# A change to a kernel

A Trainium2 kernel in Tile for eight cores. Each change is traced through the code before it is run; then its result is given, and at the end why.

## The inputs

From the reference program:

~~~python
D_MODEL = 1024
BATCH = 1
SEQ = 512
DEPTH = 2
CHUNK = 64
Q_BLOCK = 128
HEAD_DIM = 64
N_HEADS_DIFF = 4
DIFF_V_DIM = 2 * HEAD_DIM
N_HEADS_SB = 8
N_HEADS_FOX = 8
W_DIFF = N_HEADS_DIFF * DIFF_V_DIM
W_SB = N_HEADS_SB * HEAD_DIM
W_FOX = N_HEADS_FOX * HEAD_DIM
D_MIX = W_DIFF + W_SB + W_FOX
ROT_DIM = HEAD_DIM // 4
ROPE_THETA = 500000.0
NORM_EPS = 1e-6
IN_SPLITS = [W_DIFF, W_DIFF, W_DIFF, W_DIFF,
             W_SB, W_SB, W_SB, W_SB,
             W_FOX, W_FOX, W_FOX, W_FOX,
             N_HEADS_FOX]
D_IN = sum(IN_SPLITS)
kernel_name = "hybrid_diff_stickbreak_fox_block"
_drawn_inputs = setup_float32
def setup_float32(seed: int = 0) -> dict:
    key = jax.random.key(0)
    ks = jax.random.split(key, 8)
    x = jax.random.normal(ks[0], (BATCH, SEQ, D_MODEL), jnp.float32)
    w_in = jax.random.normal(ks[1], (DEPTH, D_MODEL, D_IN), jnp.float32) * D_MODEL ** -0.5
    forget_bias = jax.random.uniform(ks[2], (DEPTH, N_HEADS_FOX), jnp.float32, minval=1.0, maxval=4.0)
    diff_lambda = 0.1 * jax.random.normal(ks[3], (DEPTH, 4, HEAD_DIM), jnp.float32)
    diff_subln = 1.0 + 0.02 * jax.random.normal(ks[4], (DEPTH, DIFF_V_DIM), jnp.float32)
    w_out = jax.random.normal(ks[5], (DEPTH, D_MIX, D_MODEL), jnp.float32) * D_MIX ** -0.5
    pre_norm = 1.0 + 0.02 * jax.random.normal(ks[6], (DEPTH, D_MODEL), jnp.float32)
    post_norm = 1.0 + 0.02 * jax.random.normal(ks[7], (DEPTH, D_MODEL), jnp.float32)
    return {"x": x, "w_in": w_in, "forget_bias": forget_bias, "diff_lambda": diff_lambda,
            "diff_subln": diff_subln, "w_out": w_out, "pre_norm": pre_norm, "post_norm": post_norm}
def setup_float32(seed=0):
    import zlib
    import numpy as np
    out = dict(_drawn_inputs(seed))
    spreads = {}
    factors = {'diff_subln': 10.127}
    for name, (base, spread) in spreads.items():
        noise = np.random.default_rng([zlib.crc32(name.encode()), seed]).standard_normal(out[name].shape)
        drawn = base * np.exp(spread * noise) if base else spread * noise
        out[name] = __import__('jax').numpy.asarray(drawn.astype(out[name].dtype))
    for name, factor in factors.items():
        out[name] = (out[name] * factor).astype(out[name].dtype)
    return out
def setup_inputs():
    return {k: jnp.asarray(v).astype(jnp.bfloat16) for k, v in setup_float32(0).items()}
~~~

## The kernel

This version passes the check below.

~~~python
import math
from contextlib import ExitStack
import ml_dtypes
import numpy as np
import concourse.bass as bass
from concourse import mybir
from concourse.replica_groups import get_cc_xor_peer_info
AF = mybir.ActivationFunctionType
OP = mybir.AluOpType
BF = mybir.dt.bfloat16
F32 = mybir.dt.float32
X = mybir.AxisListType.X
G8 = [list(range(8))]
EPS = 1e-6
NEG = -1e30
BIG = 1e18
def input_shard_spec():
    return {}
def _bank(parts):
    off, o = {}, 0
    for name, a in parts:
        off[name] = (o, a.shape[1])
        o += a.shape[1]
    return off, np.concatenate([a for _, a in parts], axis=1).astype(ml_dtypes.bfloat16)
def _consts():
    p = np.arange(128)[:, None]
    f = np.arange(128)[None, :]
    masks = [
        ("cmask", np.where(f > p, NEG, 0.0)),
        ("dmask", np.where((p < 64) & (f[:, 64:] >= 64), NEG, 0.0)),
        ("smask", np.where(p >= f, NEG, 0.0)),
        ("ltri", np.where(p >= f, -1.0, 0.0)),
        ("tri", np.where(p <= f, 1.0, 0.0)),
    ]
    inv = 500000.0 ** (-np.arange(0, 16, 2, dtype=np.float64) / 16)
    ang = np.arange(512)[None, :] * inv[:, None]
    rope = np.zeros((2, 16, 2, 512))
    for b, s in ((0, 0.125), (1, 1.0)):
        for d in (0, 8):
            rope[b, d:d + 8, 0] = np.cos(ang) * s
            rope[b, d:d + 8, 1] = np.sin(ang) * (-s if d == 0 else s)
    return _bank(masks) + (rope.astype(ml_dtypes.bfloat16),)
def kernel(tc, ins, outs):
    nc = tc.nc
    x, w_in, w_out = ins["x"][0], ins["w_in"], ins["w_out"]
    out = outs[0][0]
    COFF, cdata, rdata = _consts()
    cdram = nc.inline_tensor(cdata, name="cbank")
    roped = nc.inline_tensor(rdata.reshape(32, 1024), name="ropebank")
    eyed = nc.inline_tensor(np.eye(128).astype(ml_dtypes.bfloat16), name="eyebank")
    pp = np.arange(128)
    paird = nc.inline_tensor(np.where(pp[:, None] % 64 == pp[None, :] % 64, 1.0 / 1024, 0.0).astype(np.float32),
                             name="pairbank")
    comp = np.zeros((8, 128, 2), np.float32)
    for r in range(8):
        comp[r, :, 0] = 1.0 if r % 2 == 0 else 0.0
        comp[r, :, 1] = 0.0 if r % 2 == 0 else -1.0
    compd = nc.inline_tensor(comp, name="compbank")
    nc.scalar.preload_act_table_set("natural_log_exp_and_others")
    with ExitStack() as es:
        cp = es.enter_context(tc.sbuf_pool(name="const", bufs=1))
        wp = es.enter_context(tc.sbuf_pool(name="w", bufs=1))
        ap_ = es.enter_context(tc.sbuf_pool(name="act", bufs=1))
        wk = es.enter_context(tc.sbuf_pool(name="work", bufs=1))
        sm = es.enter_context(tc.sbuf_pool(name="small", bufs=4))
        pR = es.enter_context(tc.psum_pool(name="pR", bufs=2))
        pS = es.enter_context(tc.psum_pool(name="pS", bufs=3))
        pZ = es.enter_context(tc.psum_pool(name="pZ", bufs=3))
        def rbank():
            return pR.tile([128, 512], F32, name="r")
        def sbank():
            return pS.tile([128, 512], F32, name="s")
        def zbank():
            return pZ.tile([128, 512], F32, name="z")
        gains = [cp.tile([128, 2, 512], BF, name=f"gain{i}") for i in range(2)]
        gpre = [gains[0][:, l, :] for l in range(2)]
        gpost = [gains[1][:, l, :] for l in range(2)]
        def by_half(ap):
            return ap.rearrange("o (h c) -> h o c", h=2).to_broadcast([2, 64, 512])
        cb = cp.tile([128, cdata.shape[1]], BF, name="cb")
        triones = cp.tile([128, 512], BF, name="triones")
        pairf = cp.tile([128, 128], F32, name="pairf")
        ident = cp.tile([128, 128], BF, name="ident")
        pid = nc.sync.partition_id()
        rope = cp.tile([128, 2, 512], BF, name="rope")
        gath = [cp.tile([128, 8, 256], BF, name=f"gath{i}") for i in range(2)]
        warmt = cp.tile([128, 512], BF, name="warmt")
        nc.gpsimd.memset(warmt[:], 0.0)
        nc.gpsimd.memset(rope[:, 1, :], 0.0)
        nc.gpsimd.memset(rope[0:64, 0, :], 0.125)
        nc.gpsimd.memset(rope[64:128, 0, :], 1.0)
        xo = cp.tile([128, 512], BF, name="xo")
        nc.sync.dma_start(out=xo[:], in_=x[bass.ds(pid * 64, 64), :].rearrange("t (h c) -> h t c", h=2))
        nc.scalar.dma_start(out=pairf[:], in_=paird[:, :])
        nc.scalar.dma_start(out=ident[:], in_=eyed[:, :])
        nc.sync.dma_start(out=gpre[0], in_=by_half(ins["pre_norm"][0:1, :]))
        lv = cp.tile([128, 2, 4, 64], BF, name="lv")
        nc.gpsimd.dma_start(
            out=lv[:].rearrange("p a b c -> p (a b c)"),
            in_=ins["diff_lambda"].rearrange("(o a) b c -> o (a b c)", o=1).to_broadcast([128, 512]))
        queue = []
        depths = [4]
        def ld(dst, src):
            depth = depths[0]
            d = nc.sync.dma_start(out=dst, in_=src)
            queue.append(d)
            if len(queue) > depth:
                tc.add_manual_dep(d.ins, queue[-1 - depth].ins.name,
                                  mybir.DependencyInfo(mybir.DependencyClass.Sync, mybir.DependencyReason.DATA),
                                  reason="keep the queue short")
        def C(name, a=0, b=None):
            o, n = COFF[name]
            return cb[:, o + a:o + (n if b is None else b)]
        W = []
        for l in range(2):
            W.append(dict(
                qk=[wp.tile([128, 8, 128], BF, name=f"wqk{l}{i}") for i in range(4)],
                v=wp.tile([128, 8, 257], BF, name=f"wv{l}"),
                ga=wp.tile([128, 8, 512], BF, name=f"wga{l}"),
                o=wp.tile([128, 12, 1024], BF, name=f"wo{l}"),
            ))
        def wr(l):
            return w_in[l].rearrange("(k p) n -> p k n", p=128)
        qbase = [(0, 512), (2048, 2560), (4096, 4608), (3584, 5632)]
        def load_T(l, T):
            for half in range(2):
                ld(W[l]["qk"][T][:, :, 64 * half:64 * half + 64], wr(l)[:, :, bass.ds(pid * 64 + qbase[T][half], 64)])
        def load_ff(l):
            with nc.allow_non_contiguous_dma(reason="one forget column"):
                ld(W[l]["v"][:, :, 256:257], wr(l)[:, :, bass.ds(pid + 6144, 1)])
        def load_v(l):
            v, s = W[l]["v"], wr(l)
            ld(v[:, :, 0:64], s[:, :, bass.ds(pid * 64 + 3072, 64)])
            ld(v[:, :, 128:256], s[:, :, bass.ds((pid // 2) * 128 + 1024, 128)])
            ld(v[:, :, 64:128], s[:, :, bass.ds(pid * 64 + 5120, 64)])
        def load_ga(l):
            for i in range(4):
                ld(W[l]["ga"][:, 2 * i:2 * i + 2, :], wr(l)[:, 2 * i:2 * i + 2, 1536:2048])
        def load_wo(l, held=0):
            for m in range(4):
                for i in range(2):
                    r0 = 512 + 512 * i + 128 * m
                    ld(W[l]["o"][64 * i:64 * i + 64, 4 + 2 * m:6 + 2 * m, :],
                       w_out[l, r0:r0 + 128, :].rearrange("(k p) n -> p k n", p=64))
            for m in range(4 - held):
                load_wo_row(l, m)
        def load_wo_row(l, m):
            ld(W[l]["o"][:, m, :], w_out[l, 128 * m:128 * m + 128, :])
        fb = cp.tile([128, 2], BF, name="fb")
        subl = cp.tile([128, 2], BF, name="subl")
        cmp_ = cp.tile([128, 2], F32, name="cmp")
        load_T(0, 0)
        load_T(0, 1)
        for b in range(2):
            nc.sync.dma_start(out=rope[64 * b:64 * b + 16, :, :],
                              in_=roped[16 * b:16 * b + 16, :].rearrange("p (a c) -> p a c", a=2))
        with nc.allow_non_contiguous_dma(reason="small columns"):
            nc.sync.dma_start(out=cmp_[:], in_=compd[bass.ds(pid, 1), :, :].rearrange("o p c -> (o p) c"))
            nc.sync.dma_start(out=subl[:], in_=ins["diff_subln"].rearrange("l p -> p l"))
            nc.sync.dma_start(out=fb[:], in_=ins["forget_bias"][:, bass.ds(pid, 1)].rearrange("l o -> o l")
                              .to_broadcast([128, 2]))
        n0 = len(queue)
        depths[0] = 5
        load_T(0, 2)
        ld(cb[:], cdram[:, :])
        load_ff(0)
        load_v(0)
        behind_gather = queue[n0:]
        ld(triones[:, 0:128], cdram[:, COFF["tri"][0]:COFF["tri"][0] + 128])
        load_T(0, 3)
        load_ga(0)
        ld(gpre[1], by_half(ins["pre_norm"][1:2, :]))
        for l in range(2):
            ld(gpost[l], by_half(ins["post_norm"][l:l + 1, :]))
        load_wo(0)
        behind_gather = [behind_gather]
        QS, KS = [ap_.tile([64, 512], BF, name=n) for n in ("QS", "KS")]
        QD, KD = [ap_.tile([128, 512], BF, name=n)[64:128, :] for n in ("QD", "KD")]
        QF, KF = [ap_.tile([64, 512], BF, name=n) for n in ("QF", "KF")]
        V = ap_.tile([128, 4, 256], BF, name="V")
        negone = cp.tile([128, 128], BF, name="negone")
        mean = cp.tile([128, 128], BF, name="mean")
        nc.gpsimd.memset(negone[:], -1.0)
        nc.gpsimd.memset(triones[:, 128:512], 1.0)
        nc.gpsimd.memset(mean[:], 1.0 / 128)
        epst = cp.tile([128, 1], F32, name="epst")
        nc.vector.memset(epst[:], EPS)
        tiny = cp.tile([128, 1], F32, name="tiny")
        nc.vector.memset(tiny[:], 2.0 ** -64)
        ln64 = cp.tile([128, 1], F32, name="ln64")
        nc.vector.memset(ln64[:], -64 * math.log(2.0))
        onet = cp.tile([128, 1], F32, name="onet")
        nc.vector.memset(onet[:], 1.0)
        lam = cp.tile([128, 2], F32, name="lam")
        coef = cp.tile([128, 2], F32, name="coef")
        sublf = cp.tile([128, 2], F32, name="sublf")
        lprod = cp.tile([128, 2, 2, 64], F32, name="lprod")
        lsum = cp.tile([128, 4], F32, name="lsum")
        lexp = cp.tile([128, 2, 2], F32, name="lexp")
        def small_setup():
            nc.vector.tensor_mul(lprod[:], lv[:, :, 0::2, :], lv[:, :, 1::2, :])
            nc.vector.tensor_reduce(lsum[:], lprod[:].rearrange("p a b c -> p (a b) c"), X, OP.add)
            nc.scalar.activation(lexp[:].rearrange("p a b -> p (a b)"), lsum[:], AF.Exp)
            nc.vector.tensor_sub(lam[:].unsqueeze(2), lexp[:, :, 0:1], lexp[:, :, 1:2])
            for l in range(2):
                li = 0.8 - 0.6 * math.exp(-0.3 * l)
                nc.vector.tensor_scalar(lam[:, l:l + 1], lam[:, l:l + 1], li, None, OP.add)
                nc.vector.tensor_scalar(coef[:, l:l + 1], lam[:, l:l + 1], cmp_[:, 1:2], cmp_[:, 0:1], OP.mult, OP.add)
                nc.vector.tensor_scalar(sublf[:, l:l + 1], subl[:, l:l + 1], 1.0 - li, None, OP.mult)
        xg = cp.tile([128, 512], F32, name="xg")
        def rsqrt_of(src, bias=None):
            lg = sm.tile([128, 1], F32, name="lg")
            nc.scalar.activation(lg[:], src, AF.Ln, bias=epst[:] if bias is None else bias)
            rs = sm.tile([128, 1], F32, name="rs")
            nc.scalar.activation(rs[:], lg[:], AF.Exp, scale=-0.5)
            return rs
        st = [cp.tile([128, 3, 4], F32, name=f"st{l}") for l in range(2)]
        nc.vector.memset(st[0][:, 1:3, 3:4], 0.0)
        def send_h(l, rs):
            h = wk.tile([128, 512], BF, name="h")
            slots = (2, 2, 4)
            hown = [wk.tile([128, n, 64], BF, name=f"hown{i}") for i, n in enumerate(slots)]
            hT = [ap_.tile([128, n, 512], BF, name=f"hT{l}{i}") for i, n in enumerate(slots)]
            halves = [slice(256 * i, 256 * i + 256) for i in range(2)]
            if l == 1:
                for s in halves:
                    nc.vector.scalar_tensor_tensor(hp[:, s], ygg[:, s], r1[:], xg[:, s], OP.mult, OP.add)
            banks = [rbank(), rbank(), sbank()]
            pts = [b[:].bitcast(BF) for b in banks]
            for i, s in enumerate(halves):
                if l == 0:
                    nc.vector.scalar_tensor_tensor(h[:, s], xo[:, s], rs[:], gpre[l][:, s], OP.mult, OP.mult)
                elif i == 0:
                    nc.scalar.activation(h[:, s], hp[:, s], AF.Copy, scale=rs[:])
                else:
                    nc.vector.tensor_scalar(h[:, s], hp[:, s], rs[:], None, OP.mult)
                for c in range(2):
                    c0 = 256 * i + 128 * c
                    dst = pts[c][:, 0:128] if i == 0 else pts[2][:, 128 * c:128 * c + 128]
                    nc.tensor.transpose(dst, h[:, c0:c0 + 128], ident[:])
            for i in range(2):
                nc.scalar.copy(hown[i][:].rearrange("p h t -> p (h t)"), pts[i][:, 0:128])
            last = nc.vector.tensor_copy(hown[2][:].rearrange("p k t -> p (k t)"), pts[2][:, 0:256])
            for d in behind_gather[l]:
                tc.add_manual_dep(d.ins, last.ins.name,
                                  mybir.DependencyInfo(mybir.DependencyClass.Sync, mybir.DependencyReason.DATA),
                                  reason="keep the gather's way free")
            if l == 0:
                small_setup()
            else:
                nc.vector.scalar_tensor_tensor(xn[:], yg[:], r1[:], xo[:], OP.mult, OP.add)
            wps = sbank() if l == 0 else None
            for _ in range(4 if l == 0 else 0):
                nc.tensor.matmul(wps[:], lhsT=warmt[:, 0:128], rhs=warmt[:], start=True, stop=True)
            with tc.collective(replica_groups=G8, shared_outs=[t[:] for t in hT], sems=3) as cc:
                inc = [cc.remote_dma_broadcast_einops(hT[i][:], hown[i][:], remote_sem=cc.sems[i],
                                                      repeat="R p k t -> S p k (R t)") for i in range(3)]
                for i in range(3):
                    cc.wait_inc(cc.sems[i], inc[i], acquire=[hT[i][:]])
            order = [(0, 0, 0), (4, 0, 1), (1, 1, 0), (5, 1, 1), (2, 2, 0), (6, 2, 1), (3, 2, 2), (7, 2, 3)]
            return order, hT, hown
        by_hand = es.enter_context(ExitStack())
        by_hand.enter_context(tc.manual_schedule(engines={mybir.EngineType.PE, mybir.EngineType.Activation,
                                                          mybir.EngineType.DVE, mybir.EngineType.Pool}))
        wps = rbank()
        for _ in range(4):
            nc.tensor.matmul(wps[:], lhsT=warmt[:, 0:128], rhs=warmt[:], start=True, stop=True)
        junk = wk.tile([128, 512], BF, name="junk")
        nc.scalar.activation(junk[:], xo[:], AF.Square, accum_out=st[0][:, 0, 3:4])
        ps0 = rbank()
        nc.tensor.matmul(ps0[:, 0:1], lhsT=pairf[:], rhs=st[0][:, 0, 3:4], start=True, stop=True)
        for _ in range(3):
            nc.tensor.matmul(wps[:], lhsT=warmt[:, 0:128], rhs=warmt[:], start=True, stop=True)
        rs = rsqrt_of(ps0[:, 0:1])
        xcur = xo
        zloc = [(0, 0), (1, 0), (2, 0), (2, 256)]
        zw = [512, 384, 384]
        sloc = [(2, 256), (2, 0), (1, 0), (0, 0)]
        poff = [0, 128, 384, 768]
        for l in range(2):
            w = W[l]
            order, hT, hown = send_h(l, rs)
            def mm_h(ps_ap, T, oi):
                k, i, s = order[oi]
                return nc.tensor.matmul(ps_ap, lhsT=w["qk"][T][:, k, :], rhs=hT[i][:, s, :], start=(oi == 0),
                                        stop=(oi == 7))
            class Silu:
                def __init__(self, ps, n, tag, scale=None):
                    self.ps, self.scale = ps, scale
                    self.e = wk.tile([128, n], F32, name=f"ge{tag}")
                    self.out = wk.tile([128, n], BF if scale is None else F32, name=f"sg{tag}")
                    self.parts = [slice(0, n)]
                    for s_ in self.parts:
                        nc.scalar.activation(self.e[:, s_], ps[:, s_], AF.Exp, scale=-1.0)
                def sigmoid(self):
                    for s_ in self.parts:
                        nc.scalar.activation(self.e[:, s_], self.e[:, s_], AF.Ln, bias=tiny[:], scale=2.0 ** -64)
                    for s_ in self.parts:
                        nc.scalar.activation(self.e[:, s_], self.e[:, s_], AF.Exp, scale=-1.0, bias=ln64[:])
                def mul(self):
                    for s_ in self.parts:
                        if self.scale is None:
                            nc.vector.tensor_mul(self.out[:, s_], self.e[:, s_], self.ps[:, s_])
                        else:
                            nc.vector.scalar_tensor_tensor(self.out[:, s_], self.e[:, s_], self.scale,
                                                           self.ps[:, s_], OP.mult, OP.mult)
                    return self.out
            def warm(n, rhs):
                ps = sbank()
                for _ in range(n):
                    nc.tensor.matmul(ps[:], lhsT=ident[:], rhs=rhs, start=True, stop=True)
            def gate_mm():
                psg = zbank()
                for hh in range(4):
                    for oi, (k, i, s) in enumerate(order):
                        nc.tensor.matmul(psg[:, 64 * hh:64 * hh + 64], lhsT=w["ga"][:, k, 128 * hh:128 * hh + 128],
                                         rhs=hown[i][:, s, :], start=(oi == 0), stop=(oi == 7))
                return psg[:, 0:256]
            if l == 1:
                sga = Silu(gate_mm(), 256, "a", sublf[:, l:l + 1])
                warm(3, A[0][:])
                sga.sigmoid()
                sga.mul()
            p0, p1 = rbank(), rbank()
            for piece in (range(0, 2), range(2, 4), range(4, 8)):
                for ps, T in ((p0, 0), (p1, 1)):
                    for oi in piece:
                        first_mm = mm_h(ps[:], T, oi)
            if l == 1:
                depths[0] = 3
                n0 = len(queue)
                load_T(1, 3)
                load_wo(1)
                for d in queue[n0:]:
                    tc.add_manual_dep(d.ins, first_mm.ins.name,
                                      mybir.DependencyInfo(mybir.DependencyClass.Sync, mybir.DependencyReason.DATA),
                                      reason="keep the gather's way free")
            R0 = wk.tile([128, 512], BF, name="R0")
            nc.scalar.copy(R0[:], p0[:])
            sh = wk.tile([128, 512], BF, name="ropesh")
            nc.vector.stream_shuffle(sh[:], R0[:], list(range(8, 16)) + list(range(0, 8)) + list(range(16, 32)))
            t1 = wk.tile([128, 512], BF, name="ropet1")
            nc.vector.tensor_mul(t1[:], R0[:], rope[:, 0, :])
            t2 = wk.tile([128, 512], BF, name="ropet2")
            nc.vector.tensor_mul(t2[:], sh[:], rope[:, 1, :])
            nc.vector.tensor_add(QD, t1[0:64, :], t2[0:64, :])
            nc.vector.tensor_add(KD, t1[64:128, :], t2[64:128, :])
            nc.scalar.activation(QS[:], p1[0:64, :], AF.Copy, scale=0.125)
            nc.scalar.copy(KS[:], p1[64:128, :])
            p2 = rbank()
            for oi in range(8):
                mm_h(p2[:], 2, oi)
            nc.scalar.activation(QF[:], p2[0:64, :], AF.Copy, scale=0.125)
            nc.scalar.copy(KF[:], p2[64:128, :])
            nu = sm.tile([128, 4], F32, name="nu")
            def vproj(t):
                ps = rbank()
                for oi, (k, i, s) in enumerate(order):
                    nc.tensor.matmul(ps[:, 0:257], lhsT=hT[i][:, s, 128 * t:128 * t + 128], rhs=w["v"][:, k, :],
                                     start=(oi == 0), stop=(oi == 7))
                return ps
            def v_ff(t, ps):
                nc.vector.tensor_scalar(nu[:, t:t + 1], ps[:, 256:257], fb[:, l:l + 1], -1.0, OP.add, OP.mult)
            def vevac(t, ps):
                if t < 2:
                    nc.scalar.copy(V[:, t, :], ps[:, 0:256])
                else:
                    nc.vector.tensor_copy(V[:, t, :], ps[:, 0:256])
            zb = [zbank() for _ in range(3)]
            def zap(j, q0=None):
                b, o = zloc[j]
                q0 = j * 128 if q0 is None else q0
                return zb[b][:, o + q0 - j * 128:o + 512 - j * 128]
            sp = [wk.tile([128, 512], BF, name=f"sp{b}") for b in range(3)]
            sbe = [wk.tile([128, 512], F32, name=f"sbe{b}") for b in range(3)]
            def spap(j, q0=None):
                b, o = zloc[j]
                q0 = j * 128 if q0 is None else q0
                return sp[b][:, o + q0 - j * 128:o + 512 - j * 128]
            def z_mm(j):
                nc.tensor.matmul(zap(j), lhsT=KS[:, 128 * j:128 * j + 128], rhs=QS[:, 128 * j:512],
                                 start=(j != 3), stop=True, skip_group_check=True)
            def z_mask():
                for j in (2, 3, 1, 0):
                    b, o = zloc[j]
                    nc.tensor.matmul(zb[b][:, o:o + 128], lhsT=ident[:], rhs=C("smask"), start=False, stop=True,
                                     skip_group_check=True)
            def z_exp(b):
                nc.scalar.activation(sbe[b][:, 0:zw[b]], zb[b][:, 0:zw[b]], AF.Exp)
            def z_min(b):
                nc.vector.tensor_scalar(sbe[b][:, 0:zw[b]], sbe[b][:, 0:zw[b]], BIG, None, OP.min)
            def z_ln(b):
                nc.scalar.activation(sbe[b][:, 0:zw[b]], sbe[b][:, 0:zw[b]], AF.Ln, bias=onet[:])
            def z_sp(b):
                nc.vector.tensor_max(sp[b][:, 0:zw[b]], zb[b][:, 0:zw[b]], sbe[b][:, 0:zw[b]])
            class Softmax:
                def __init__(self, Q, K, mask, coefc, tag):
                    self.Q, self.K, self.mask, self.coefc, self.tag = Q, K, mask, coefc, tag
                    self.sb = [sbank() for _ in range(3)]
                    self.P = wk.tile([128, 1280], BF, name=f"P{tag}")
                    self.nm = sm.tile([128, 4], F32, name=f"nm{tag}")
                    self.rsum = sm.tile([128, 4], F32, name=f"rsum{tag}")
                    self.rinv = sm.tile([128, 4], F32, name=f"rinv{tag}")
                    self.PT = [None] * 4
                def S(self, i):
                    b, o = sloc[i]
                    return self.sb[b][:, o:o + 128 * (i + 1)]
                def Pi(self, i):
                    return self.P[:, poff[i]:poff[i] + 128 * (i + 1)]
                def forget(self, i, f_):
                    S = self.S(i)
                    for b in range(i + 1):
                        lt = f_[:, b:b + 1].to_broadcast([128, 128])
                        nc.tensor.matmul(S[:, 128 * b:128 * (i + 1)], lhsT=lt, rhs=triones[:, 0:128 * (i + 1 - b)],
                                         start=False, stop=True, skip_group_check=True)
                def score(self, i):
                    nc.tensor.matmul(self.S(i), lhsT=self.Q[:, 128 * i:128 * i + 128],
                                     rhs=self.K[:, 0:128 * (i + 1)], start=(i != 0), stop=True,
                                     skip_group_check=True)
                def masks(self, ii=(3, 2, 1, 0)):
                    m = 128 if self.mask == "cmask" else 64
                    for i in ii:
                        S, n = self.S(i), 128 * (i + 1)
                        nc.tensor.matmul(S[:, n - m:n], lhsT=ident[:], rhs=C(self.mask), start=False, stop=True,
                                         skip_group_check=True)
                def max(self, i):
                    nc.vector.tensor_reduce(self.nm[:, i:i + 1], self.S(i), X, OP.max, negate=True)
                def exp(self, i):
                    nc.scalar.activation(self.Pi(i), self.S(i), AF.Exp, bias=self.nm[:, i:i + 1],
                                         accum_out=self.rsum[:, i:i + 1])
                def norm(self, i, eng=nc.vector):
                    nc.vector.reciprocal(self.rinv[:, i:i + 1], self.rsum[:, i:i + 1])
                    if self.coefc is None:
                        eng.tensor_scalar(self.Pi(i), self.Pi(i), self.rinv[:, i:i + 1], None, OP.mult)
                    else:
                        eng.tensor_scalar(self.Pi(i), self.Pi(i), self.rinv[:, i:i + 1], self.coefc, OP.mult, OP.mult)
                def transpose(self, js, bank):
                    ptf = bank()
                    pt = ptf[:].bitcast(BF)
                    n = sum(512 - 128 * j for j in js)
                    t = wk.tile([128, n], BF, name=f"PT{self.tag}{js[0]}")
                    o = 0
                    for j in js:
                        self.PT[j] = t[:, o:o + 512 - 128 * j]
                        for i in range(j, 4):
                            nc.tensor.transpose(pt[:, o:o + 128],
                                                self.P[:, poff[i] + 128 * j:poff[i] + 128 * j + 128], ident[:])
                            o += 128
                    return t, pt[:, 0:n]
            D = Softmax(QD, KD, "dmask", coef[:, l:l + 1], "d")
            for j, i in ((2, 1), (3, 0), (1, 2), (0, 3)):
                z_mm(j)
                D.score(i)
            z_mask()
            D.masks()
            for b in (2, 1, 0):
                z_exp(b)
            v0 = vproj(0)
            D.max(3)
            z_min(2)
            z_ln(2)
            z_min(1)
            v_ff(0, v0)
            vevac(0, v0)
            D.exp(3)
            v1 = vproj(1)
            z_ln(1)
            D.max(2)
            z_min(0)
            v_ff(1, v1)
            vevac(1, v1)
            D.exp(2)
            v2 = vproj(2)
            z_sp(2)
            z_ln(0)
            D.norm(3, nc.gpsimd)
            D.max(1)
            D.max(0)
            D.exp(1)
            D.norm(2, nc.gpsimd)
            v_ff(2, v2)
            vevac(2, v2)
            v3 = vproj(3)
            F = Softmax(QF, KF, "cmask", None, "f")
            for i in (3, 2, 1, 0):
                F.score(i)
            fe = sm.tile([128, 4], F32, name="fe")
            fs = sm.tile([128, 4], BF, name="fs")
            v_ff(3, v3)
            nc.scalar.activation(fe[:], nu[:], AF.Exp)
            D.exp(0)
            z_sp(1)
            nc.vector.tensor_scalar(fe[:], fe[:], BIG, None, OP.min)
            nc.scalar.activation(fe[:], fe[:], AF.Ln, bias=onet[:])
            D.norm(1, nc.gpsimd)
            D.norm(0, nc.gpsimd)
            if l == 0:
                nc.gpsimd.tensor_mul(xg[:], xo[:], gpre[1])
            nc.vector.tensor_max(fs[:], fe[:], nu[:])
            nc.scalar.copy(V[:, 3, :], v3[:, 0:256])
            z_sp(0)
            def z_cum(j):
                for jj in range(3, j - 1, -1):
                    lt = C("ltri") if jj == j else negone[:]
                    nc.tensor.matmul(zap(j, 128 * jj), lhsT=lt, rhs=spap(jj), start=False, stop=True,
                                     skip_group_check=True)
            z_cum(3)
            z_cum(2)
            for i in (3, 2, 1, 0):
                F.forget(i, fs)
                F.masks((i,))
            z_cum(1)
            td = [D.transpose((2, 3), rbank)]
            z_cum(0)
            A = [wk.tile([128, 512], BF, name=f"A{b}") for b in range(3)]
            def a_exp(b):
                nc.scalar.activation(A[b][:, 0:zw[b]], zb[b][:, 0:zw[b]], AF.Exp)
            p3 = rbank()
            for oi in range(8):
                mm_h(p3[:], 3, oi)
            td.append(D.transpose((0, 1), sbank))
            a_exp(2)
            F.max(3)
            F.exp(3)
            F.max(2)
            F.exp(2)
            F.max(1)
            F.max(0)
            a_exp(1)
            F.exp(1)
            F.exp(0)
            nc.vector.tensor_copy(td[0][0][:], td[0][1])
            a_exp(0)
            F.norm(3)
            F.norm(2)
            F.norm(1)
            F.norm(0)
            nc.vector.tensor_copy(td[1][0][:], td[1][1])
            sgs = Silu(p3[:], 512, "s")
            sgs.sigmoid()
            tf = [F.transpose((2, 3), zbank), F.transpose((0, 1), zbank)]
            nc.vector.tensor_copy(tf[0][0][:], tf[0][1])
            nc.vector.tensor_copy(tf[1][0][:], tf[1][1])
            po = rbank()
            for j in range(4):
                nc.tensor.matmul(po[:, 128 * j:512], lhsT=V[:, j, 128:256], rhs=D.PT[j], start=(j == 0), stop=True,
                                 skip_group_check=True)
            py = sbank()
            for j in range(4):
                b, o = zloc[j]
                nc.tensor.matmul(py[0:64, 128 * j:512], lhsT=V[:, j, 0:64], rhs=A[b][:, o:o + 512 - 128 * j],
                                 start=(j == 0), stop=(j == 3), skip_group_check=True, tile_position=(0, 0))
                nc.tensor.matmul(py[64:128, 128 * j:512], lhsT=V[:, j, 64:128], rhs=F.PT[j],
                                 start=(j == 0), stop=(j == 3), skip_group_check=True, tile_position=(0, 64))
            if l == 0:
                sga_ps = gate_mm()
            else:
                for g in gath:
                    nc.gpsimd.memset(g[:], 0.0)
            warm(3 if l == 0 else 5, A[0][:])
            od = wk.tile([128, 512], BF, name="od")
            nc.scalar.copy(od[:], po[:])
            sgs.mul()
            yb = wk.tile([128, 512], BF, name="yb")
            ylast = nc.vector.tensor_mul(yb[:], py[:], sgs.out[:])
            if l == 0:
                n0 = len(queue)
                depths[0] = 3
                load_T(1, 0)
                load_T(1, 1)
                load_ga(1)
                tc.add_manual_dep(queue[n0].ins, ylast.ins.name,
                                  mybir.DependencyInfo(mybir.DependencyClass.Sync, mybir.DependencyReason.DATA),
                                  reason="keep the exchange's way free")
                n0 = len(queue)
                load_T(1, 2)
                load_ff(1)
                load_v(1)
                behind_gather.append(queue[n0:])
            orecv = wk.tile([128, 8, 64], BF, name="orecv")
            yrecv = wk.tile([128, 8, 64], BF, name="yrecv")
            with tc.collective(replica_groups=G8, shared_outs=[orecv[:], yrecv[:]], sems=2) as cc:
                pairs = [(orecv, od), (yrecv, yb)]
                incs = [cc.remote_dma_broadcast_einops(dst[:], src[:].rearrange("p (s t) -> p s t", s=8),
                                                       remote_sem=cc.sems[i], rearrange="R p S t -> S p R t")
                        for i, (dst, src) in enumerate(pairs)]
                for i, (dst, _) in enumerate(pairs):
                    cc.wait_inc(cc.sems[i], incs[i], acquire=[dst[:]])
            if l == 0:
                sga = Silu(sga_ps, 256, "a", sublf[:, l:l + 1])
                sga.sigmoid()
            o4 = orecv[:].rearrange("p (h c) t -> p h c t", c=2)
            oc = wk.tile([128, 256], F32, name="oc")
            nc.vector.tensor_add(oc[:].rearrange("p (h t) -> p h t", h=4), o4[:, :, 0, :], o4[:, :, 1, :])
            osq = wk.tile([128, 256], BF, name="osq")
            nc.vector.tensor_mul(osq[:], oc[:], oc[:])
            pm = sbank()
            nc.tensor.matmul(pm[:, 0:256], lhsT=mean[:], rhs=osq[:], start=True, stop=True)
            if l == 0:
                sga.mul()
            lg = wk.tile([128, 256], F32, name="dlg")
            nc.scalar.activation(lg[:], pm[:, 0:256], AF.Ln, bias=epst[:])
            nc.scalar.activation(lg[:], lg[:], AF.Exp, scale=-0.5)
            nc.vector.tensor_mul(oc[:], oc[:], sga.out[:])
            ya = wk.tile([128, 4, 64], BF, name="ya")
            nc.vector.tensor_mul(ya[:].rearrange("p h t -> p (h t)"), oc[:], lg[:])
            pyo = [rbank(), rbank(), sbank()]
            yg = wk.tile([128, 512], F32, name="yg")
            pst = sbank()
            cuts = ((0, 224), (224, 192), (416, 96))
            def out_mm(i, kks):
                c0_, n_ = cuts[i]
                for kk in kks:
                    lt = ya[:, kk, :] if kk < 4 else yrecv[:, kk - 4, :]
                    for hf in range(2):
                        c0 = 512 * hf + c0_
                        nc.tensor.matmul(pyo[i][64 * hf:64 * hf + 64, 0:n_], lhsT=lt,
                                         rhs=w["o"][:, kk, c0:c0 + n_], start=(kk == 4), stop=(kk == 3),
                                         tile_position=(0, 64 * hf))
            ks = list(range(4, 12)) + list(range(4))
            out_mm(0, ks[0:8])
            out_mm(1, ks[0:8])
            out_mm(0, ks[8:12])
            out_mm(1, ks[8:12])
            out_mm(2, ks)
            junk2 = wk.tile([128, 512], BF, name="junk2")
            junk3 = wk.tile([128, 512], BF, name="junk3")
            sl = [slice(c, c + n_) for c, n_ in cuts]
            def post(i):
                y = pyo[i][:, 0:cuts[i][1]]
                if l == 0:
                    nc.vector.tensor_mul(yg[:, sl[i]], y, gpost[l][:, sl[i]])
                nc.scalar.activation(junk[:, sl[i]], y, AF.Square, accum_out=st[l][:, i, 0:1])
                if l == 1:
                    nc.vector.tensor_mul(yg[:, sl[i]], y, gpost[l][:, sl[i]])
            def moment1(i):
                if l == 0:
                    nc.vector.scalar_tensor_tensor(junk3[:, sl[i]], yg[:, sl[i]], 2.0, xo[:, sl[i]], OP.mult,
                                                   OP.mult, accum_out=st[l][:, i, 1:2])
            def moment2(i):
                if l == 0:
                    if i < 2:
                        nc.scalar.activation(junk2[:, sl[i]], yg[:, sl[i]], AF.Square, accum_out=st[l][:, i, 2:3])
                        return
                    nc.vector.scalar_tensor_tensor(junk3[:, sl[i]], yg[:, sl[i]], 1.0, yg[:, sl[i]], OP.mult,
                                                   OP.mult, accum_out=st[l][:, i, 2:3])
            post(0)
            post(1)
            moment1(0)
            moment2(0)
            moment2(1)
            post(2)
            for i in (1, 2):
                moment1(i)
            moment2(2)
            if l == 0:
                hp = wk.tile([128, 512], F32, name="hp")
                ygg = wk.tile([128, 512], F32, name="ygg")
                nc.vector.tensor_mul(ygg[:], yg[:], gpre[1])
            n = 4 if l == 0 else 1
            for i in range(3):
                nc.tensor.matmul(pst[:, 0:n], lhsT=pairf[:], rhs=st[l][:, i, 0:n], start=(i == 0), stop=(i == 2))
            if l == 0:
                warm(6, A[0][:])
            lgy = sm.tile([128, 1], F32, name="lg")
            nc.scalar.activation(lgy[:], pst[:, 0:1], AF.Ln, bias=epst[:])
            if l == 0:
                mq = sm.tile([128, 4], F32, name="mq")
                nc.scalar.copy(mq[:], pst[:, 0:4])
            r1 = sm.tile([128, 1], F32, name="rs")
            nc.scalar.activation(r1[:], lgy[:], AF.Exp, scale=-0.5)
            if l == 0:
                xn = wk.tile([128, 512], F32, name="xn0")
                ms = sm.tile([128, 4], F32, name="ms")
                nc.vector.tensor_scalar(ms[:, 2:3], mq[:, 3:4], -1.0, None, OP.mult)
                nc.vector.tensor_scalar(ms[:, 3:4], mq[:, 3:4], EPS, None, OP.add)
                nc.vector.scalar_tensor_tensor(ms[:, 0:1], mq[:, 2:3], r1[:], mq[:, 1:2], OP.mult, OP.add)
                nc.vector.scalar_tensor_tensor(ms[:, 1:2], ms[:, 0:1], r1[:], ms[:, 2:3], OP.mult, OP.max)
                rs = rsqrt_of(ms[:, 1:2], ms[:, 3:4])
                xcur = xn
        xl = [wk.tile([128, 256], BF, name=f"xl{i}") for i in range(2)]
        for i in range(2):
            s = slice(256 * i, 256 * i + 256)
            nc.vector.scalar_tensor_tensor(xl[i][:], yg[:, s], r1[:], xcur[:, s], OP.mult, OP.add)
        by_hand.close()
        parts = [(i, hf) for i in range(2) for hf in range(2)]
        with tc.collective(replica_groups=G8, shared_outs=[g[:] for g in gath], sems=4) as cc:
            for arm in tc.SwitchCoreId([mybir.EngineType.Pool]):
                rank = arm.logical % 8
                to = [get_cc_xor_peer_info(arm.logical - rank + q, q, node_id_4=arm.node_id_4) for q in range(8)]
                me = to[rank]
                for n, (i, hf) in enumerate(parts):
                    p = slice(64 * hf, 64 * hf + 64)
                    cc.remote_dma(gath[i][p, rank, :], xl[i][p, :], remote_sem=cc.sems[n], pid=me.peer_pid,
                                  routing_id=me.peer_routing_id, dma_engine_mask=me.peer_dma_mask)
                if rank == 0:
                    for n, (i, hf) in enumerate(parts):
                        cc.wait_inc(cc.sems[n], sum(t.peer_dma_mask.bit_count() for t in to),
                                    acquire=[gath[i][64 * hf:64 * hf + 64]])
        for i in range(2):
            for hf in range(2):
                c0 = 512 * hf + 256 * i
                eng = nc.sync if hf == 0 else nc.scalar
                eng.dma_start(out=out[:, c0:c0 + 256].rearrange("(r t) c -> t r c", r=8),
                              in_=gath[i][64 * hf:64 * hf + 64, :, :])
~~~

## The check

Each version is built for the chip and then run in the instruction-level simulator with its race detector on. The run must end, and the outputs must be finite and agree with the reference within bounds. A version can fail by a data race, a semaphore race, a deadlock, NaN or inf, wrong values, a read of memory that it has not written, or a refusal by the build. The simulator fills memory that was never written with NaN and refuses most reads of bytes that still belong to an earlier tile. Tile gives a tile its slot at its first write; tiles of one tag take their slots in the order in which the code first writes them, while other ready work may be reordered; a deadlock over slots is found when the kernel is built. The race detector takes semaphore waits and drains, with what follows from them, as order. Queue order serves between TensorE's matmuls and transposes, except in the row-tile case below; on another engine it does not order a compute instruction's write after an earlier compute instruction's read, whatever the distance. It also counts as data races, when nothing orders them, two engines on one PSUM bank and 32-partition quadrant, reads included; two matmuls from different row tiles of one tiling mode into one bank and quadrant; and two Pool instructions in which different Q7 cores both read or both write the same 16 partitions, the cores being counted from each operand's start partition. A wait on an engine's compute instruction covers its earlier compute instructions. Most reads of SBUF or PSUM bytes last written under another tensor's name are refused, padding included.

## Change 1, to the kernel above

~~~diff
--- before.py
+++ after.py
@@ -26,9 +26,10 @@
     p = np.arange(128)[:, None]
     f = np.arange(128)[None, :]
     masks = [
-        ("cmask", np.where(f > p, NEG, 0.0)),
         ("dmask", np.where((p < 64) & (f[:, 64:] >= 64), NEG, 0.0)),
         ("smask", np.where(p >= f, NEG, 0.0)),
+        ("pad", np.zeros((128, 64))),
+        ("cmask", np.where(f > p, NEG, 0.0)),
         ("ltri", np.where(p >= f, -1.0, 0.0)),
         ("tri", np.where(p <= f, 1.0, 0.0)),
     ]
@@ -94,10 +95,7 @@
         nc.scalar.dma_start(out=pairf[:], in_=paird[:, :])
         nc.scalar.dma_start(out=ident[:], in_=eyed[:, :])
         nc.sync.dma_start(out=gpre[0], in_=by_half(ins["pre_norm"][0:1, :]))
-        lv = cp.tile([128, 2, 4, 64], BF, name="lv")
-        nc.gpsimd.dma_start(
-            out=lv[:].rearrange("p a b c -> p (a b c)"),
-            in_=ins["diff_lambda"].rearrange("(o a) b c -> o (a b c)", o=1).to_broadcast([128, 512]))
+        lv = cp.tile([64, 2, 4], BF, name="lv")
         queue = []
         depths = [4]
         def ld(dst, src):
@@ -154,17 +152,18 @@
         for b in range(2):
             nc.sync.dma_start(out=rope[64 * b:64 * b + 16, :, :],
                               in_=roped[16 * b:16 * b + 16, :].rearrange("p (a c) -> p a c", a=2))
-        with nc.allow_non_contiguous_dma(reason="small columns"):
-            nc.sync.dma_start(out=cmp_[:], in_=compd[bass.ds(pid, 1), :, :].rearrange("o p c -> (o p) c"))
-            nc.sync.dma_start(out=subl[:], in_=ins["diff_subln"].rearrange("l p -> p l"))
-            nc.sync.dma_start(out=fb[:], in_=ins["forget_bias"][:, bass.ds(pid, 1)].rearrange("l o -> o l")
-                              .to_broadcast([128, 2]))
         n0 = len(queue)
         depths[0] = 5
         load_T(0, 2)
-        ld(cb[:], cdram[:, :])
+        ld(cb[:, 0:256], cdram[:, 0:256])
         load_ff(0)
         load_v(0)
+        with nc.allow_non_contiguous_dma(reason="small columns"):
+            ld(fb[:], ins["forget_bias"][:, bass.ds(pid, 1)].rearrange("l o -> o l").to_broadcast([128, 2]))
+            ld(lv[:].rearrange("c l a -> c (l a)"), ins["diff_lambda"].rearrange("l a c -> c (l a)"))
+            ld(cmp_[:], compd[bass.ds(pid, 1), :, :].rearrange("o p c -> (o p) c"))
+            ld(subl[:], ins["diff_subln"].rearrange("l p -> p l"))
+        ld(cb[:, 256:], cdram[:, 256:])
         behind_gather = queue[n0:]
         ld(triones[:, 0:128], cdram[:, COFF["tri"][0]:COFF["tri"][0] + 128])
         load_T(0, 3)
@@ -194,19 +193,24 @@
         lam = cp.tile([128, 2], F32, name="lam")
         coef = cp.tile([128, 2], F32, name="coef")
         sublf = cp.tile([128, 2], F32, name="sublf")
-        lprod = cp.tile([128, 2, 2, 64], F32, name="lprod")
-        lsum = cp.tile([128, 4], F32, name="lsum")
+        lprod = cp.tile([64, 2, 2], F32, name="lprod")
         lexp = cp.tile([128, 2, 2], F32, name="lexp")
-        def small_setup():
-            nc.vector.tensor_mul(lprod[:], lv[:, :, 0::2, :], lv[:, :, 1::2, :])
-            nc.vector.tensor_reduce(lsum[:], lprod[:].rearrange("p a b c -> p (a b) c"), X, OP.add)
-            nc.scalar.activation(lexp[:].rearrange("p a b -> p (a b)"), lsum[:], AF.Exp)
-            nc.vector.tensor_sub(lam[:].unsqueeze(2), lexp[:, :, 0:1], lexp[:, :, 1:2])
+        onef = cp.tile([64, 128], F32, name="onef")
+        nc.gpsimd.memset(onef[:], 1.0)
+        def lambda_sums():
+            nc.vector.tensor_mul(lprod[:], lv[:, :, 0::2], lv[:, :, 1::2])
+            ls = sbank()
+            nc.tensor.matmul(ls[:, 0:4], lhsT=onef[:], rhs=lprod[:].rearrange("p a b -> p (a b)"), start=True,
+                             stop=True)
+            return ls
+        def lambdas(ls):
+            nc.scalar.activation(lexp[:].rearrange("p a b -> p (a b)"), ls[:, 0:4], AF.Exp)
+            nc.gpsimd.tensor_sub(lam[:].unsqueeze(2), lexp[:, :, 0:1], lexp[:, :, 1:2])
             for l in range(2):
                 li = 0.8 - 0.6 * math.exp(-0.3 * l)
-                nc.vector.tensor_scalar(lam[:, l:l + 1], lam[:, l:l + 1], li, None, OP.add)
-                nc.vector.tensor_scalar(coef[:, l:l + 1], lam[:, l:l + 1], cmp_[:, 1:2], cmp_[:, 0:1], OP.mult, OP.add)
-                nc.vector.tensor_scalar(sublf[:, l:l + 1], subl[:, l:l + 1], 1.0 - li, None, OP.mult)
+                nc.gpsimd.tensor_scalar(lam[:, l:l + 1], lam[:, l:l + 1], li, None, OP.add)
+                nc.gpsimd.tensor_scalar(coef[:, l:l + 1], lam[:, l:l + 1], cmp_[:, 1:2], cmp_[:, 0:1], OP.mult, OP.add)
+                nc.gpsimd.tensor_scalar(sublf[:, l:l + 1], subl[:, l:l + 1], 1.0 - li, None, OP.mult)
         xg = cp.tile([128, 512], F32, name="xg")
         def rsqrt_of(src, bias=None):
             lg = sm.tile([128, 1], F32, name="lg")
@@ -215,7 +219,8 @@
             nc.scalar.activation(rs[:], lg[:], AF.Exp, scale=-0.5)
             return rs
         st = [cp.tile([128, 3, 4], F32, name=f"st{l}") for l in range(2)]
-        nc.vector.memset(st[0][:, 1:3, 3:4], 0.0)
+        nc.vector.memset(st[0][:, 2:3, 3:4], 0.0)
+        nc.vector.memset(st[0][:, 1:2, 2:3], 0.0)
         def send_h(l, rs):
             h = wk.tile([128, 512], BF, name="h")
             slots = (2, 2, 4)
@@ -228,12 +233,11 @@
             banks = [rbank(), rbank(), sbank()]
             pts = [b[:].bitcast(BF) for b in banks]
             for i, s in enumerate(halves):
-                if l == 0:
-                    nc.vector.scalar_tensor_tensor(h[:, s], xo[:, s], rs[:], gpre[l][:, s], OP.mult, OP.mult)
-                elif i == 0:
-                    nc.scalar.activation(h[:, s], hp[:, s], AF.Copy, scale=rs[:])
+                hp_ = xgp if l == 0 else hp
+                if i == 0:
+                    nc.scalar.activation(h[:, s], hp_[:, s], AF.Copy, scale=rs[:])
                 else:
-                    nc.vector.tensor_scalar(h[:, s], hp[:, s], rs[:], None, OP.mult)
+                    nc.vector.tensor_scalar(h[:, s], hp_[:, s], rs[:], None, OP.mult)
                 for c in range(2):
                     c0 = 256 * i + 128 * c
                     dst = pts[c][:, 0:128] if i == 0 else pts[2][:, 128 * c:128 * c + 128]
@@ -245,9 +249,7 @@
                 tc.add_manual_dep(d.ins, last.ins.name,
                                   mybir.DependencyInfo(mybir.DependencyClass.Sync, mybir.DependencyReason.DATA),
                                   reason="keep the gather's way free")
-            if l == 0:
-                small_setup()
-            else:
+            if l == 1:
                 nc.vector.scalar_tensor_tensor(xn[:], yg[:], r1[:], xo[:], OP.mult, OP.add)
             wps = sbank() if l == 0 else None
             for _ in range(4 if l == 0 else 0):
@@ -266,9 +268,14 @@
         for _ in range(4):
             nc.tensor.matmul(wps[:], lhsT=warmt[:, 0:128], rhs=warmt[:], start=True, stop=True)
         junk = wk.tile([128, 512], BF, name="junk")
-        nc.scalar.activation(junk[:], xo[:], AF.Square, accum_out=st[0][:, 0, 3:4])
+        xgp = wk.tile([128, 512], F32, name="xgp")
+        nc.scalar.activation(junk[:, 0:288], xo[:, 0:288], AF.Square, accum_out=st[0][:, 0, 3:4])
+        nc.vector.scalar_tensor_tensor(junk[:, 288:512], xo[:, 288:512], 1.0, xo[:, 288:512], OP.mult, OP.mult,
+                                       accum_out=st[0][:, 1, 3:4])
+        nc.vector.tensor_mul(xgp[:], xo[:], gpre[0])
         ps0 = rbank()
-        nc.tensor.matmul(ps0[:, 0:1], lhsT=pairf[:], rhs=st[0][:, 0, 3:4], start=True, stop=True)
+        for i in range(2):
+            nc.tensor.matmul(ps0[:, 0:1], lhsT=pairf[:], rhs=st[0][:, i, 3:4], start=(i == 0), stop=(i == 1))
         for _ in range(3):
             nc.tensor.matmul(wps[:], lhsT=warmt[:, 0:128], rhs=warmt[:], start=True, stop=True)
         rs = rsqrt_of(ps0[:, 0:1])
@@ -462,13 +469,16 @@
             z_min(1)
             v_ff(0, v0)
             vevac(0, v0)
+            if l == 0:
+                ls = lambda_sums()
+                lambdas(ls)
             D.exp(3)
             v1 = vproj(1)
+            vevac(1, v1)
             z_ln(1)
             D.max(2)
             z_min(0)
             v_ff(1, v1)
-            vevac(1, v1)
             D.exp(2)
             v2 = vproj(2)
             z_sp(2)
@@ -482,21 +492,22 @@
             vevac(2, v2)
             v3 = vproj(3)
             F = Softmax(QF, KF, "cmask", None, "f")
-            for i in (3, 2, 1, 0):
+            for i in (3, 2):
                 F.score(i)
             fe = sm.tile([128, 4], F32, name="fe")
+            na = sm.tile([128, 4], F32, name="na")
             fs = sm.tile([128, 4], BF, name="fs")
             v_ff(3, v3)
-            nc.scalar.activation(fe[:], nu[:], AF.Exp)
+            nc.vector.tensor_scalar(na[:], nu[:], 0.0, -1.0, OP.abs_max, OP.mult)
+            nc.scalar.activation(fe[:], na[:], AF.Exp)
+            nc.scalar.activation(fe[:], fe[:], AF.Ln, bias=onet[:])
             D.exp(0)
             z_sp(1)
-            nc.vector.tensor_scalar(fe[:], fe[:], BIG, None, OP.min)
-            nc.scalar.activation(fe[:], fe[:], AF.Ln, bias=onet[:])
+            nc.vector.scalar_tensor_tensor(fs[:], nu[:], 0.0, fe[:], OP.max, OP.add)
             D.norm(1, nc.gpsimd)
             D.norm(0, nc.gpsimd)
             if l == 0:
                 nc.gpsimd.tensor_mul(xg[:], xo[:], gpre[1])
-            nc.vector.tensor_max(fs[:], fe[:], nu[:])
             nc.scalar.copy(V[:, 3, :], v3[:, 0:256])
             z_sp(0)
             def z_cum(j):
@@ -506,18 +517,23 @@
                                      skip_group_check=True)
             z_cum(3)
             z_cum(2)
-            for i in (3, 2, 1, 0):
+            for i in (3, 2):
+                F.forget(i, fs)
+                F.masks((i,))
+            for i in (1, 0):
+                F.score(i)
+            for i in (1, 0):
                 F.forget(i, fs)
                 F.masks((i,))
             z_cum(1)
             td = [D.transpose((2, 3), rbank)]
-            z_cum(0)
             A = [wk.tile([128, 512], BF, name=f"A{b}") for b in range(3)]
             def a_exp(b):
                 nc.scalar.activation(A[b][:, 0:zw[b]], zb[b][:, 0:zw[b]], AF.Exp)
             p3 = rbank()
             for oi in range(8):
                 mm_h(p3[:], 3, oi)
+            z_cum(0)
             td.append(D.transpose((0, 1), sbank))
             a_exp(2)
             F.max(3)
@@ -530,13 +546,13 @@
             F.exp(1)
             F.exp(0)
             nc.vector.tensor_copy(td[0][0][:], td[0][1])
-            a_exp(0)
             F.norm(3)
             F.norm(2)
             F.norm(1)
             F.norm(0)
             nc.vector.tensor_copy(td[1][0][:], td[1][1])
             sgs = Silu(p3[:], 512, "s")
+            a_exp(0)
             sgs.sigmoid()
             tf = [F.transpose((2, 3), zbank), F.transpose((0, 1), zbank)]
             nc.vector.tensor_copy(tf[0][0][:], tf[0][1])
@@ -560,20 +576,22 @@
             warm(3 if l == 0 else 5, A[0][:])
             od = wk.tile([128, 512], BF, name="od")
             nc.scalar.copy(od[:], po[:])
+            yb = wk.tile([128, 512], BF, name="yb")
+            sgs.parts = [slice(0, 256), slice(256, 512)]
             sgs.mul()
-            yb = wk.tile([128, 512], BF, name="yb")
-            ylast = nc.vector.tensor_mul(yb[:], py[:], sgs.out[:])
+            for s_ in sgs.parts:
+                ylast = nc.vector.tensor_mul(yb[:, s_], py[:, s_], sgs.out[:, s_])
             if l == 0:
                 n0 = len(queue)
-                depths[0] = 3
+                depths[0] = 4
                 load_T(1, 0)
                 load_T(1, 1)
                 load_ga(1)
+                load_T(1, 2)
                 tc.add_manual_dep(queue[n0].ins, ylast.ins.name,
                                   mybir.DependencyInfo(mybir.DependencyClass.Sync, mybir.DependencyReason.DATA),
                                   reason="keep the exchange's way free")
                 n0 = len(queue)
-                load_T(1, 2)
                 load_ff(1)
                 load_v(1)
                 behind_gather.append(queue[n0:])
@@ -639,16 +657,16 @@
                                                    OP.mult, accum_out=st[l][:, i, 1:2])
             def moment2(i):
                 if l == 0:
-                    if i < 2:
-                        nc.scalar.activation(junk2[:, sl[i]], yg[:, sl[i]], AF.Square, accum_out=st[l][:, i, 2:3])
+                    if i == 0:
+                        a = slice(sl[0].start, sl[1].stop)
+                        nc.scalar.activation(junk2[:, a], yg[:, a], AF.Square, accum_out=st[l][:, 0, 2:3])
                         return
-                    nc.vector.scalar_tensor_tensor(junk3[:, sl[i]], yg[:, sl[i]], 1.0, yg[:, sl[i]], OP.mult,
+                    nc.vector.scalar_tensor_tensor(junk2[:, sl[i]], yg[:, sl[i]], 1.0, yg[:, sl[i]], OP.mult,
                                                    OP.mult, accum_out=st[l][:, i, 2:3])
             post(0)
             post(1)
             moment1(0)
             moment2(0)
-            moment2(1)
             post(2)
             for i in (1, 2):
                 moment1(i)
~~~

### Trace

1. The diff, hunk by hunk.
 - `_consts`: mask order becomes dmask 64, smask 128, pad 64, cmask 128, ltri 128, tri 128 columns.
 - `lv` becomes [64, 2, 4]; its Pool DMA goes.
 - The small-column loads go through `ld`; `cb` is loaded as 0:256 and 256:.
 - `small_setup` becomes `lambda_sums` (DVE, PE, tag "s" of `pS`) and `lambdas` (ACT, Pool); `onef` is new.
 - The memsets of `st[0]` change.
 - `send_h` reads `xgp` for l = 0 and drops `small_setup`.
 - The first statistic is split 288 and 224 between ACT and DVE, with two matmuls into `ps0`.
 - For l == 0, `lambda_sums()` and `lambdas(ls)` stand before `D.exp(3)`; `vevac(1, v1)` moves up.
 - `F.score` is split; softplus uses `na`; `z_cum(0)` and `a_exp(0)` move.
 - `sgs.parts` has two slices; `load_T(1, 2)` moves and its depth is 4.
 - `moment2` covers columns 0:416 on ACT and 416:512 on DVE.

2. Mask bank. Offsets are dmask 0, smask 64, pad 192, cmask 256, ltri 384, tri 512, end 640. The first load of 256 columns covers dmask and smask, used by `D.masks` and `z_mask`. The second covers cmask and ltri, used later. `C(name)` takes offsets from `COFF`, and `triones` takes its columns from `COFF["tri"][0]` in DRAM. Every mask column has a writer.

3. Lambda arithmetic. `lv[:, :, 0::2]` is [64, 2, 2], and so is `lprod`. `onef` is [64, 128] and the flattened `lprod` is [64, 4], so the product is [128, 4] holding the sum over c in every partition. The order (l, pair) is that of the old `lsum`. `lv` is written by its DMA with c on partitions, `onef` by the Pool memset. The Pool ops in `lambdas` read `lexp`, `cmp_`, `subl`, all in SBUF, so the rule that GpSimd has no PSUM access is kept. Values close.

4. Statistics. `st[0][:, 0, 3]` comes from ACT and `st[0][:, 1, 3]` from DVE; the two `ps0` matmuls read exactly these, start on the first, stop on the second. For the later n = 4 matmuls: column 3 of row 2 is memset 0, column 2 of row 1 is memset 0, and column 2 of row 0 now holds columns 0:416 because `a` runs from 0 to 416. Row 2 column 2 comes from `moment2(2)`. `post(0)` and `post(1)` write `yg` 0:416 first. The `junk` and `junk2` halves are disjoint. `xgp` is written whole before either half is read. Nothing left open.

5. PSUM slots at `lambda_sums`. The pool is `pS = ... bufs=3`, and `sbank()` always uses the name "s", so three slots serve every such tile. Does `ls` find a free one? `D = Softmax(QD, ...)` calls `sbank()` three times. The loop `for j, i in ((2, 1), (3, 0), (1, 2), (0, 3))` first writes `D.sb[2]` at i = 1, again at i = 0, then `D.sb[1]` at i = 2, then `D.sb[0]` at i = 3. Earlier "s" tiles in l = 0 are the transpose bank and the `wps` of `send_h`, both older and done. After `D.score(3)` all three slots belong to D.

6. Who gives one back? `sloc = [(2, 256), (2, 0), (1, 0), (0, 0)]`: `D.sb[0]` is last read by `D.exp(3)`, `D.sb[1]` by `D.exp(2)`, `D.sb[2]` by `D.exp(0)`. The printed order around the call is:
 - `D.max(3)` ... `vevac(0, v0)`
 - `ls = lambda_sums()`, whose matmul is the first write of `ls`
 - `lambdas(ls)`, whose first line is `nc.scalar.activation(lexp..., ls[:, 0:4], AF.Exp)`
 - `D.exp(3)`.
 All D exps stand after `lambdas`, and all run on ACT.

7. Can ACT run `D.exp(3)` ahead of the `lexp` Exp? The whole layer loop lies within `by_hand`, opened by `tc.manual_schedule(engines={PE, Activation, DVE, Pool})` and closed only after `xl`. The engines named there, ACT among them, keep the written order, and the Trainium skill's PSUM page states that the ScalarE queue is strict FIFO. So the chain is: the `ls` matmul needs a slot; the earliest slot is released by `D.exp(3)`; `D.exp(3)` stands behind the `lexp` Exp on ACT; the `lexp` Exp needs the `ls` matmul. This is a closed cycle in layer 0, on every schedule that keeps the written order.

8. A check on the slot model with other "s" tiles. `F = Softmax(...)` writes `F.sb[0]` and `F.sb[1]` after `D.exp(3)`, `D.exp(2)` and `D.exp(1)`, and ACT has nothing needing F before `D.exp(0)`; the (1, 0) scores come after `D.exp(0)`. `D.transpose((0, 1), sbank)` needs an F slot: `F.exp(3)` frees it, and before that ACT does only `a_exp(2)`, which needs `z_cum(3)` and `z_cum(2)`, earlier on PE. Those close, and they differ from step 7 in exactly that ACT's prior work does not read the blocked tile.

9. Remaining places. `F.score(1)` has start true and opens `F.sb[2]`, then `F.score(0)` writes with start false into columns whose bits are left clear: right. `na = -|nu|`, and `fs = max(nu, 0) + ln(1 + exp(na))`, which is softplus without overflow. `z_cum(0)` still precedes `a_exp(0)`, which precedes the zbank transposes that need its slot. `vevac(1, v1)` on ACT and `v_ff(1, v1)` on DVE read one bank; Tile serialises same-bank accesses of two engines. `sgs.parts` splits `mul` and the `yb` product, not the Exp over the full width, which came first. No further fault shows.

10. Weighing. The arithmetic and the loads hold up. The slot cycle of `ls` against `D.sb` is certain and is met while the build allots slots, before any value is computed. The forecast is a deadlock.

Verdict before the run: it deadlocks (chance of passing: 4 in 100).

### Result

The version deadlocked.

~~~text
concourse.bass_interp.DeadlockException: Deadlock detected!
Tile s_378 (needed by I-379, InstMatmult from kernel.py::203) is waiting for a slot of tag 's' (without tag= or offset=, a tile's tag is its name) of pool 'pS' (bufs=3); all of that tag's slots are held by s_336, s_337, s_338.
If the tiles on a line above must be live at the same time, raise bufs= for their tag or give some of them another tag.
Core 0, ins I-380, InstActivation from kernel.py::207 deadlocked waiting for instruction I-379, InstMatmult from kernel.py::203 to complete in instruction I-380
Core 0, ins I-381, InstTensorTensor from kernel.py::208 deadlocked waiting for instruction I-380, InstActivation from kernel.py::207 to complete in instruction I-381
Core 0, ins I-382, InstTensorScalarPtr from kernel.py::211 deadlocked waiting for instruction I-381, InstTensorTensor from kernel.py::208 to complete in instruction I-382
Core 0, ins I-383, InstTensorScalarPtr from kernel.py::212 deadlocked waiting for instruction I-381, InstTensorTensor from kernel.py::208 to complete in instruction I-383
Core 0, ins I-383, InstTensorScalarPtr from kernel.py::212 deadlocked waiting for instruction I-382, InstTensorScalarPtr from kernel.py::211 to complete in instruction I-383
Core 0, ins I-384, InstTensorScalarPtr from kernel.py::213 deadlocked waiting for instruction I-383, InstTensorScalarPtr from kernel.py::212 to start in instruction I-384
Core 0, ins I-385, InstTensorScalarPtr from kernel.py::211 deadlocked waiting for instruction I-381, InstTensorTensor from kernel.py::208 to complete in instruction I-385
Core 0, ins I-385, InstTensorScalarPtr from kernel.py::211 deadlocked waiting for instruction I-384, InstTensorScalarPtr from kernel.py::213 to start in instruction I-385
Core 0, ins I-386, InstTensorScalarPtr from kernel.py::212 deadlocked waiting for instruction I-381, InstTensorTensor from kernel.py::208 to complete in instruction I-386
Core 0, ins I-386, InstTensorScalarPtr from concourse/ke
~~~

## Trying a fix

Steps 5 to 7 found this: `s_378` is `ls`, `I-379` its matmul and `I-380` the `lexp` Exp; `s_336`, `s_337`, `s_338` are D's banks. The sums need a slot outside 's'. Tag 'r' has one, as `p2` is evacuated on ACT before.

~~~diff
--- before.py
+++ after.py
@@ -200,5 +200,5 @@
         def lambda_sums():
             nc.vector.tensor_mul(lprod[:], lv[:, :, 0::2], lv[:, :, 1::2])
-            ls = sbank()
+            ls = rbank()
             nc.tensor.matmul(ls[:, 0:4], lhsT=onef[:], rhs=lprod[:].rearrange("p a b -> p (a b)"), start=True,
                              stop=True)
~~~

`ls` takes the slot that `p2` leaves after the `QF` and `KF` evacuations. `v1` then waits for `v0`, which `v_ff(0)` and `vevac(0)` release, and `v2` waits for the `lexp` Exp, whose operands are earlier work. Both waits point backwards, and no PSUM bank is added. The remaining risk is a second fault in the moved loads, Pool operations or softplus, hidden because the first run stopped early. None shows in the code. Chance of passing: 86 in 100.

The patched version stopped with an error in the simulator.

~~~text
concourse.bass_interp.WorkerFailure: Worker process crashed during simulation: 1 (exit code 1), 2 (exit code 1), 3 (exit code 1), 4 (exit code 1), 5 (exit code 1), 6 (exit code 1), 7 (exit code 1), 8 (exit code 1)
Worker 1 raised NotImplementedError: DVE TensorScalarPtr wait:S[DVE_88]>=31 out=[dt.float32@na_443_set:[[4, 128], [1, 4]]] in=[dt.float32@nu_326_set:[[4, 128], [1, 4]], 0, -1] op0=AluOpType.abs_max reverse0=False op1=AluOpType.mult reverse1=False apply_transpose=False is_tensor_scalar_addr=False is_scalar_tensor_tensor=False is_tensor_tensor_scan=False negate_second_output=False  update:S[DVE_88]++1 layer=timed_kernel: abs_max has no VectorE implementation on trn2 (neuron-cc rejects it); use GpSimd
(The other workers' errors are in this exception's `raised`, and on stderr.)
~~~

### A second try, on top of the first

The slot deadlock is gone: the run now reaches the simulator, where a fault that it hid shows. Worker 1 stops at a DVE TensorScalarPtr that reads `nu_326` and writes `na_443` with scalars 0 and -1, op0 `abs_max` and op1 `mult`; the message says that `abs_max` has no VectorE implementation on trn2. That is the `nc.vector.tensor_scalar(na[:], nu[:], 0.0, -1.0, OP.abs_max, OP.mult)` added by change 1, the only printed use of the operation. The repair is to supply `-|nu|`, so that the Exp cannot overflow, from operations VectorE has. The minimum of `nu * -1` and `nu` is that value. One `scalar_tensor_tensor` with `OP.mult` and `OP.min` gives it and stays on VectorE, where the message's proposal of GpSimd would add two engine crossings.

~~~diff
--- before.py
+++ after.py
@@ -499,5 +499,5 @@
             fs = sm.tile([128, 4], BF, name="fs")
             v_ff(3, v3)
-            nc.vector.tensor_scalar(na[:], nu[:], 0.0, -1.0, OP.abs_max, OP.mult)
+            nc.vector.scalar_tensor_tensor(na[:], nu[:], -1.0, nu[:], OP.mult, OP.min)
             nc.scalar.activation(fe[:], na[:], AF.Exp)
             nc.scalar.activation(fe[:], fe[:], AF.Ln, bias=onet[:])
~~~

For either sign of `nu` the new line gives `-|nu|`, so `fe` becomes ln(1 + exp(-|nu|)) and `fs` the softplus as intended. Both operations are already used on VectorE, both inputs are the same SBUF tile, and the instruction keeps its place, its output and its readers, so no slot or order changes. What remains is a fault later in the layer or a wrong value, neither computed before this stop; none is visible. Chance of passing: 90 in 100.

The patched version passed the check.

The patched version passes, so the slot for `ls` and the VectorE minimum hold together in the simulator; it was not run on a chip. Both faults are cured. Given up in layer 0: `v1` no longer has a slot while `v0` is evacuated. "The sums need a slot outside 's'" is too wide: after `D.exp(3)`, which frees a slot of 's', `ls` could stay in that tag. That place is untried. "would add two engine crossings" is false: DVE to ACT becomes DVE to Pool to ACT, one more.

## Why change 1 failed

The deciding rule is that of the code's pool: a tile takes its slot at its first write, and where the tag is full that write waits for the last use of a holder. Here that use is `D.exp(3)`, which under `tc.manual_schedule` keeps its written place on ACT, behind the Exp that reads `ls`. Before the change the sums came from `nc.vector.tensor_reduce` into `lsum` in SBUF, so they took no PSUM slot.

The second rule comes from the simulator's message: VectorE on trn2 has no `abs_max`, and neuron-cc rejects it. The old lines avoided it by capping the Exp with `BIG` and taking the larger of `fe` and `nu`. This fault plays no part in the deadlock, which stopped the build first.

On a chip. The build stops while the instructions are being ordered, so no program exists and nothing reaches a chip.

The trace in hindsight. Steps 5 to 7 decided it and hold: three slots held by D, and an ACT order that puts the reader of `ls` before `D.exp(3)`.

Step 9's "No further fault shows" is false: it weighed the softplus by its arithmetic alone and did not ask whether VectorE has `OP.abs_max`; the first try's run showed that it has not. Step 9 is also wrong that the two zbank transposes need the slot that `a_exp(0)` frees: `a_exp(2)` and `a_exp(1)` free the two slots they take. Nothing in the outcome turns on this. The patched version's pass supports, in the simulator, the lambda arithmetic, the statistics and the score split of steps 3, 4 and 9, which it keeps.

To carry over. When a hand-ordered kernel gains a tile of a full tag, find which instruction frees the first slot and check whether it stands, on its engine, behind an instruction that waits for the new tile, directly or through others. Check too that the engine has each operation that a change brings in.
